# A change to a kernel

A Trainium2 kernel in raw Bass. Each change is traced through the code before it is run; then its result is given, and at the end why.

## The inputs

From the reference program:

~~~python
D_MODEL = 1024
BATCH = 1
SEQ = 128
DEPTH = 1
DEC_BATCH = 1
DEC_SEQ = 512
PAST_LEN = 128
GRID_W = 64
CONV_WIDTH = D_MODEL // 2
DN_HEADS = 4
DN_DK = (D_MODEL // 2) // DN_HEADS
DN_DV = (D_MODEL // 2) // DN_HEADS
DN_KEY = DN_HEADS * DN_DK
DN_VAL = DN_HEADS * DN_DV
CHUNK = 64
D_FF = 2816
N_MOD = 9
EPS = 1e-6
PROJ_DIM = 3 * CONV_WIDTH + 2 * DN_KEY + 2 * DN_VAL + 4 * DN_HEADS
SPLITS = [CONV_WIDTH, 2 * CONV_WIDTH, 3 * CONV_WIDTH,
          3 * CONV_WIDTH + 2 * DN_KEY + DN_VAL,
          3 * CONV_WIDTH + 2 * DN_KEY + 2 * DN_VAL]
kernel_name = "hybrid_conv_gdn_macaron_diffusion_step"
_drawn_inputs = setup_inputs
def setup_inputs(seed: int = 0) -> dict:
    key = jax.random.key(seed)
    ks = jax.random.split(key, 24)
    nrm = lambda k, shape, s: jax.random.normal(k, shape, jnp.float32) * s
    gain = lambda k, shape: 1.0 + 0.02 * jax.random.normal(k, shape, jnp.float32)
    dt = jnp.exp(jax.random.uniform(ks[15], (DEPTH, 2, DN_HEADS), jnp.float32,
                                    np.log(1e-3), np.log(1e-1)))
    return {
        "x_prompt": nrm(ks[0], (BATCH, SEQ, D_MODEL), 1.0),
        "x_sample": nrm(ks[1], (DEC_BATCH, DEC_SEQ, D_MODEL), 1.0),
        "state_dn_fwd": nrm(ks[2], (DEC_BATCH, DEPTH, DN_HEADS, DN_DK, DN_DV), 1.0),
        "state_dn_bwd": nrm(ks[3], (DEC_BATCH, DEPTH, DN_HEADS, DN_DK, DN_DV), 1.0),
        "c": nrm(ks[4], (DEC_BATCH, D_MODEL), 1.0),
        "c_ctx": nrm(ks[5], (D_MODEL,), 1.0),
        "w_ada": nrm(ks[6], (DEPTH, D_MODEL, N_MOD * D_MODEL), 0.5 * D_MODEL ** -0.5),
        "b_ada": nrm(ks[7], (DEPTH, N_MOD * D_MODEL), 0.02),
        "norm_ffn1": gain(ks[8], (DEPTH, D_MODEL)),
        "w_ffn1_in": nrm(ks[9], (DEPTH, D_MODEL, 2 * D_FF), D_MODEL ** -0.5),
        "w_ffn1_out": nrm(ks[10], (DEPTH, D_FF, D_MODEL), D_FF ** -0.5),
        "norm_mix": gain(ks[11], (DEPTH, D_MODEL)),
        "w_mix_in": nrm(ks[12], (DEPTH, D_MODEL, PROJ_DIM), D_MODEL ** -0.5),
        "conv_w": nrm(ks[13], (DEPTH, 3, CONV_WIDTH), 3 ** -0.5),
        "dn_conv_w": nrm(ks[14], (DEPTH, 3, 2 * DN_KEY + DN_VAL), 3 ** -0.5),
        "dn_a_log": jnp.log(jax.random.uniform(ks[16], (DEPTH, 2, DN_HEADS), jnp.float32, 1.0, 16.0)),
        "dn_dt_bias": dt + jnp.log(-jnp.expm1(-dt)),
        "dn_norm": gain(ks[17], (DEPTH, DN_DV)),
        "w_mix_out": nrm(ks[18], (DEPTH, CONV_WIDTH + DN_VAL, D_MODEL), (CONV_WIDTH + DN_VAL) ** -0.5),
        "norm_ffn2": gain(ks[19], (DEPTH, D_MODEL)),
        "w_ffn2_in": nrm(ks[20], (DEPTH, D_MODEL, 2 * D_FF), D_MODEL ** -0.5),
        "w_ffn2_out": nrm(ks[21], (DEPTH, D_FF, D_MODEL), D_FF ** -0.5),
        "norm_final": gain(ks[22], (D_MODEL,)),
    }
def setup_inputs(seed=0):
    import zlib
    import numpy as np
    out = dict(_drawn_inputs(seed))
    spreads = {}
    factors = {'state_dn_bwd': 2.887,
     'norm_ffn1': 8.0,
     'dn_norm': 64.0,
     'norm_ffn2': 21.738,
     'norm_final': 7.935}
    for name, (base, spread) in spreads.items():
        noise = np.random.default_rng([zlib.crc32(name.encode()), seed]).standard_normal(out[name].shape)
        drawn = base * np.exp(spread * noise) if base else spread * noise
        out[name] = __import__('jax').numpy.asarray(drawn.astype(out[name].dtype))
    for name, factor in factors.items():
        out[name] = (out[name] * factor).astype(out[name].dtype)
    return out
~~~

## The kernel

This version passes the check below. Parts that the changes do not touch are left out, as marked.

~~~python
from contextlib import ExitStack
import numpy as np
import concourse.bass as bass
from concourse import mybir
F32 = mybir.dt.float32
F32R = mybir.dt.float32r
BF16 = mybir.dt.bfloat16
ALU = mybir.AluOpType
ACT = mybir.ActivationFunctionType
P = 128
D = 1024
KD = D // P
# ... lines 13 to 24 left out
HEADS = 4
# ... lines 26 to 30 left out
BS = 16
# ... lines 32 to 34 left out
GROUPS_DN = 2 * NC
HPL = BPC * (BS * P + BS)
# ... lines 37 to 43 left out
U_MI = U_F1O + 3 * KD
U_MO = U_MI + 28
# ... lines 46 to 51 left out
A_MI = A_F1O + KD
A_MO = A_MI + 28
# ... lines 54 to 63 left out
def constants():
# ... lines 65 to 82 left out
    out[:, C_SUB:C_ROW] = (np.eye(BS) - np.triu(np.ones((BS, BS)), 1)).reshape(1, -1)
    return out
def hybrid_layer(nc, x_prompt, x_sample, state_f, state_b, c, c_ctx, w_ada, b_ada, norm1, w1i, w1o, norm_mix,
# ... lines 86 to 88 left out
    with ctx:
        sem = lambda name: ctx.enter_context(nc.semaphore(name))
        place = {"at": 16512}
        def sb(name, shape, dt, at=None):
            size = int(np.prod(shape[1:])) * (2 if dt == BF16 else 4)
            if at is None:
                at = place["at"]
                place["at"] += (size + 31) // 32 * 32
            return nc.alloc_sbuf_tensor_at(name, shape, dt, offset=at)
        x = sb("x", [P, KD, T], F32)
        at_h = place["at"]
        h_hi = sb("h_hi", [P, KD, T + 2], F32R)
# ... lines 101 to 106 stand in the diff
        at_wlo = place["at"]
        w_lo = sb("w_lo", [P, 2, KD * P], F32R)
        at_sa = place["at"]
# ... lines 110 to 112 left out
        at_ssq = place["at"]
# ... lines 114 to 124 left out
        ones_t = ones[:, 0:1].to_broadcast([P, P])
# ... lines 126 to 149 left out
        B = 4 * T
# ... lines 151 to 169 left out
        sel = sb("sel", [P, 2, 4, HEADS * BS], F32, at=at_g + 36 * B + 4096)
# ... lines 171 to 185 left out
        DT = per("DT")
        Erow, LTp, QKp, qgp = per("Erow"), per("LTp"), per("QKp"), per("qgp")
        spots = [at_g + 20 * B + 2048 * i for i in range(2)]
# ... lines 189 to 195 stand in the diff
        spots = [at_g + 40 * B + 2048 * i for i in range(4)] + [at_h + 2048 * i for i in range(18)] + \
                [at_g + 8 * B + 2048, at_g + 8 * B + 4096, at_g + 40 * B + 8192, at_g + 8 * B]
        one = lambda name: sb(name, [P, HEADS, P], F32, at=spots.pop(0))
# ... lines 199 to 208 left out
        W = per("W")
# ... lines 210 to 212 left out
        d_lt = nc.dram_tensor("d_lt", [(NC + 1) // 2, 2 * HEADS * HPL], F32).ap()
        d_qk, d_qg, d_ke = keep("d_qk", P * CW), keep("d_qg", P * CW), keep("d_ke", P * CW)
        d_sel = nc.dram_tensor("d_sel", [(NC + 1) // 2, 2 * 4 * P * HEADS * BS], F32).ap()
# ... lines 216 to 218 left out
        def view(t, dims):
            return bass.AP(tensor=t.tensor, offset=t.offset, ap=dims)
# ... lines 221 to 260 left out
        PART = (slice(0, TH), slice(TH, T))
        PARTW = (slice(0, TH), slice(TH, T + 2))
# ... lines 263 to 269 left out
        pk_in, solved = sem("pk_in"), sem("solved")
        in_s = in_x[3:5]
        w_in = [sem(f"w_in{s}") for s in range(2)]
        hi_ready, lo_ready, mm_done = sem("hi_ready"), sem("lo_ready"), sem("mm_done")
# ... lines 274 to 289 left out
        def seq(engine):
            count = [0]
            def link(instruction):
                count[0] += 1
                instruction.then_inc(dve_step, 1)
                engine.wait_ge(dve_step, count[0])
# ... lines 296 to 298 left out
        k_mm, u_read, kk_rdy = sem("k_mm"), sem("u_read"), sem("kk_rdy")
# ... lines 300 to 313 left out
        in_sel, st_sel, SEL_ST = pair("in_sel"), sem("st_sel"), 16 * 8
# ... lines 315 to 352 left out
            c0 = chunk(n, d)
            return d == 0 if c0 == 0 or chunk(n, 0) == chunk(n, 1) else n < (c0 if d else NC - c0)
# ... lines 355 to 361 stand in the diff
                        src[64 * d + m * odd:64 * d + m * odd + m, :, :])
            high = d if part == 2 else 1 - d
            return (view(d_sel[b, part * size + 2 * high * BS * BS:], [[BS * BS, 2], [4 * BS * BS, m // 2], [1, BS * BS]]),
                    src[64 * d + high:64 * d + 2 * m:2, :, :])
        block = ctx.enter_context(nc.Block())
        @block.sync
        def _(sp):
            for t in range(NC):
                src = x_prompt[0] if t == 0 else x_sample[0, (t - 1) * P:t * P, :]
                sp.dma_start(xin[:, t, :], src).then_inc(in_x[t], 16)
            def load_w(u, slot, src, kt, wait=True):
                if wait:
                    sp.wait_ge(lo_ready, u - 1)
                sp.dma_start(w_raw[:, slot, 0:kt * P].rearrange("p (k f) -> p k f", k=kt),
                             src).then_inc(w_in[slot], 16)
# ... lines 377 to 398 left out
            for u in range(2):
                load_w(u, u, w_in_v[0][:, :, u * FF:u * FF + P], KD, wait=False)
# ... lines 401 to 455 left out
            def prep_store(g):
# ... lines 457 to 464 left out
                sp.dma_start(view(d_qk[n, d], [[CW, P], [1, CW]]), QKp[d][:, :, :]).then_inc(st_qk[d], 16)
                if i > 0:
                    sp.wait_ge(qg_rdy[d], i)
# ... lines 468 to 481 stand in the diff
                for part in (0, 2) if b == 0 else range(4):
                    for d in range(2):
                        dst, src = solved_part(b, part, d)
                        sp.dma_start(dst, src).then_inc(st_sel, 16)
            def load_sel(n):
                if n > 1:
                    sp.wait_ge(*q_rdy(n - 2, 1))
                sp.wait_ge(st_sel, SEL_ST * (n // 2 + 1))
                for half in range(2):
                    sp.dma_start(sel[:, n % 2, 2 * half:2 * half + 2, :].rearrange("p a (h c) -> p (a h) c", c=BS),
                                 view(d_sel[n // 2, (2 * half * HEADS * chunks_of(n // 2) + n % 2) * P * BS:],
                                      [[BS, P], [chunks_of(n // 2) * P * BS, 2 * HEADS], [1, BS]])
# ... lines 494 to 499 left out
            for n in range(28):
                col = strip_col(n)
                load_w(U_MI + n, n % 2, w_mi_v[:, :, col:col + P], KD)
                if n == 1:
                    sp.wait_ge(mm_done, U_MI)
# ... lines 505 to 509 left out
                    sp.dma_start(sub["mask"][:, :, :], consts[:, C_SUB:C_SUB + BS * BS].rearrange(
                        "p (a b) -> p a b", a=BS)).then_inc(in_tri, 16)
                    sp.dma_start(gsm["adt"][:, 0:8], a_log.rearrange("a b h -> a (b h)").to_broadcast([P, 8])
                                 ).then_inc(in_tri, 16)
                    sp.dma_start(gsm["adt"][:, 8:16], dt_bias.rearrange("a b h -> a (b h)").to_broadcast([P, 8])
                                 ).then_inc(in_tri, 16)
                g = n - PREP0 - 4
                if 0 <= g < GROUPS_DN:
# ... lines 518 to 530 stand in the diff
                                 ).then_inc(in_lev, 16)
# ... lines 532 to 541 stand in the diff
                    sp.wait_ge(w_mm[d], n - 1)
                sp.wait_ge(st_qk[d], 16 * (3 * NC - 2))
                sp.dma_start(ke[d][:, :, :], view(d_ke[n, d], [[CW, P], [1, CW]])).then_inc(in_ke[d], 16)
            def load_o(n, d):
# ... lines 546 to 548 left out
                sp.dma_start(QK[d][:, :, :], view(d_qk[n, d], [[CW, P], [1, CW]])).then_inc(in_qk[d], 16)
                if n > 0:
                    sp.dma_start(qg[d][:, :, :], view(d_qg[n, d], [[CW, P], [1, CW]])).then_inc(in_qk[d], 16)
# ... lines 552 to 554 left out
            for d in range(2):
                load_ke(1, d)
            sp.wait_ge(tok_tr, 10)
# ... lines 558 to 565 stand in the diff
                load_o(n + 1, 0)
                if n + 2 < NC:
# ... lines 568 to 573 stand in the diff
                for b in range(2):
                    load_w(U_F2I + 2 * i + b, b, w_in_v[1][:, :, bass.ds(P * i + b * FF, P)], KD)
            sp.wait_ge(mm_done, U_F2I)
            load_pair(1, S0[1], 0, pair_cols(NP[1]))
            with sp.Fori(2, NP[1]) as i:
                for b in range(2):
                    load_w(U_F2I + 2 * i + b, b, w_in_v[1][:, :, bass.ds(P * i + b * FF, P)], KD)
            load_pairs(1)
            for b, (k0, k1) in enumerate(KO):
                load_w(U_F2O + 3 * KD + b, b % 2, w_out_v[1][:, k0:k1, P * (KD - 1):P * KD], k1 - k0)
# ... lines 584 to 589 left out
        def _(pe):
            def unit(u, slot, kt, hi, lo, a_slot, start=True, stop=True, k0=0, h_wait=None, wide=True,
                     between=lambda k: None):
                to, part = (accw, PARTW) if wide else (acc, PART)
                pe.wait_ge(lo_ready, u + 1)
# ... lines 595 to 606 left out
            def acc_wait(a_half, slot):
                if not (isinstance(a_half, int) and a_half == 0):
                    pe.wait_ge(acc_free[slot], a_half)
# ... lines 610 to 682 left out
            def first_pair():
# ... lines 684 to 689 left out
                for b in range(2):
                    pe.wait_ge(lo_ready, b + 1)
# ... lines 692 to 714 left out
            def swiglu_in(i, u0, a0, after=(lambda: None, lambda: None)):
                for b in range(2):
                    acc_wait(a0 // 2 + i, b)
# ... lines 718 to 737 left out
            def seven(f, s, q):
                X, Y, Z, W = xyzw[q]
# ... lines 740 to 742 left out
                if early:
                    acc_wait(A_OUT[f] // 2 - 2 + (1 if first else 2), 0)
# ... lines 745 to 751 left out
                if early:
                    acc_wait(A_OUT[f] // 2 - 2 + (1 if first else 2), 1)
# ... lines 754 to 786 left out
            def swiglu_out(u0, a0, g0, g_hi, g_lo, before=lambda j: None, after=lambda j: None, upto=KD):
                for j in range(upto):
                    s = j % 2
                    before(j)
                    acc_wait(a0 // 2 + j // 2, s)
# ... lines 792 to 890 left out
            def first_levels(k):
                if k == 2:
                    level_tr(0, 0)
                if k == 5:
                    acc_wait(A_MO // 2, 0)
                    turn_r(0, 0)
            acc_wait(A_MI // 2, 0)
            unit(U_MI, 0, KD, h_hi, h_lo, 0, h_wait=lambda k: (h_rdy, KD + k + 1))
            sum_squares(1)
            acc_wait(A_MI // 2, 1)
            unit(U_MI + 1, 1, KD, h_hi, h_lo, 1)
            spread(1)
            for n in range(2, 28):
                if n == 2:
                    unit(U_MI + n, 0, KD, h_hi, h_lo, 2)
                else:
                    acc_wait(A_MI // 2 + n // 2, n % 2)
# ... lines 908 to 1000 left out
            def o_spread(i):
# ... lines 1002 to 1008 left out
                for h in range(HEADS):
                    last = pe.transpose(hs(ps[4 + i % 3], h), rc[:, HEADS * i + h:HEADS * i + h + 1].to_broadcast([P, P]),
# ... lines 1011 to 1013 left out
            for n in range(-1, NC):
# ... lines 1015 to 1021 left out
                if n == NC - 1:
                    o_squares(0)
                    for d in range(2):
                        for half in range(2):
                            o_product(n, d, half)
# ... lines 1027 to 1033 stand in the diff
                    turn_r(nx, 0)
                    s_product(n, 1)
                    level_x(nx, 1)
                    o_product(n, 0, 0)
                if more:
# ... lines 1039 to 1043 left out
                        tokens(3)
                    turn_r(nx, 1)
                    if n >= 0:
# ... lines 1047 to 1052 stand in the diff
                    level_tr(nx, 2)
                    if n >= 0:
                        o_product(n, 1, 1)
                    if nx < NC - 1:
                        level_x(nx + 1, 0)
            def pair_tile(k, wait=None, units=(0, 1)):
# ... lines 1059 to 1061 left out
                for s in units:
                    wh, wl = (w[:, s, k * P:k * P + P] for w in (w_hi, w_lo))
                    for n, (w, m) in enumerate(((wh, hi), (wh, lo), (wl, hi))):
# ... lines 1065 to 1069 left out
            def mix_out(j):
                s = 2 if j == 2 else j % 2
                pe.wait_ge(lo_ready, U_MO + j + 1)
# ... lines 1073 to 1081 left out
            pe.wait_ge(lo_ready, U_MO + 2)
# ... lines 1083 to 1097 left out
            for j in range(2, KD):
                if j > 2:
                    acc_wait(A_MO // 2 + j // 2, j % 2)
                mix_out(j)
            acc_wait(A_F2I // 2, 0)
            unit(U_F2I, 0, KD, h_hi, h_lo, 0, h_wait=lambda k: (h_rdy, 2 * KD + k + 1))
            sum_squares(2)
            acc_wait(A_F2I // 2, 1)
            unit(U_F2I + 1, 1, KD, h_hi, h_lo, 1, between=lambda k: spread(2) if k == 3 else None)
            unit(U_F2I + 2, 0, KD, h_hi, h_lo, 2)
            acc_wait(A_F2I // 2 + 1, 1)
# ... lines 1109 to 1122 left out
            def part(u, slot, to, t0, t1, k0, k1, start, stop):
                pe.wait_ge(lo_ready, u + 1)
# ... lines 1125 to 1136 left out
            acc_wait(A_F2O // 2 + 3, 1)
# ... lines 1138 to 1140 left out
            acc_wait(A_F2O // 2 + 4, 0)
# ... lines 1142 to 1152 left out
        def _(act):
# ... lines 1154 to 1240 left out
            def part_hi(f, i, v, src):
                if i < 4:
                    act.wait_ge(*tsum(f, i))
                nc.scalar.activation(v[0][:, :, :], src, ACT.Copy).then_inc(vhi, 1)
# ... lines 1245 to 1259 left out
            def operand_hi(s, p, w, src):
                nc.scalar.activation(w[0][:, :], src, ACT.Copy).then_inc(oh_rdy, 1)
# ... lines 1262 to 1277 left out
            def seven(f, s, q, prep=True, before_c11=lambda: None):
                X, Y, Z, W = xyzw[q]
# ... lines 1280 to 1286 left out
                nc.scalar.activation(p1, X, ACT.Copy).then_inc(act_ev, 1)
# ... lines 1288 to 1299 left out
                nc.scalar.activation(c11, X, ACT.Silu).then_inc(act_ev, 1)
# ... lines 1301 to 1395 left out
            def tok(t):
                act.wait_ge(tok_tr, 2 * t + 1)
                if t == 0:
                    act.wait_ge(st_lt, 16 * NC)
                    for d in range(2):
                        act.wait_ge(st_qk[d], 16 * (3 * NC - 2))
                nc.scalar.activation(ktok[:, t, :], ps[4 if t < 2 else 1][:, :], ACT.Copy).then_inc(tok_evA, 1)
# ... lines 1403 to 1421 left out
            for n in range(28):
# ... lines 1423 to 1439 left out
                if n == 25:
                    act.wait_ge(solved, 1)
                    for part in (1, 3):
                        for d in range(2):
                            dst, src = solved_part(0, part, d)
                            act.dma_start(dst, src).then_inc(st_sel, 16)
# ... lines 1446 to 1507 left out
            def w_out(n):
                act.wait_ge(rc_rdy, 2 * n + 2)
                for d in range(2):
                    p0 = 64 * (1 - d)
                    if n > 0:
                        act.wait_ge(v_mm[d], n)
                    nc.scalar.activation(flat(W[d])[p0:p0 + 64], flat(rc_of(n, 1))[p0:p0 + 64], ACT.Copy).then_inc(wc_rdy, 1)
# ... lines 1515 to 1527 left out
            for n in range(-1, NC):
                nx = n + 1
                if n < NC - 1:
# ... lines 1531 to 1557 left out
                    if n == 3:
                        act.wait_ge(st_sel, 3 * SEL_ST)
# ... lines 1560 to 1576 left out
            act.wait_ge(w_in[0], 16 * ((U_MO + 2) // 2) + 16)
# ... lines 1578 to 1658 left out
        def _(dve):
            link = seq(dve)
            def split_lo(u, slot, kt):
                dve.wait_ge(hi_ready, u + 1)
                nc.vector.tensor_tensor(w_lo[:, slot, 0:kt * P], w_raw[:, slot, 0:kt * P],
                                        w_hi[:, slot, 0:kt * P].bitcast(F32), ALU.subtract).then_inc(lo_ready, 1)
# ... lines 1665 to 1674 left out
            def ada_cols(n, base, blocks):
# ... lines 1676 to 1678 left out
                for b in range(blocks):
                    src = adat[:, b * P:b * P + P].rearrange("p (g i) -> p g i", i=32)
# ... lines 1681 to 1692 left out
            def add_squares(m, k, t0=0, t1=T):
                dve.wait_ge(sq_rdy, NC + KD * (m - 1) + k + 1)
                src = (sa, pn)[k % 2][:, t0:t1]
                if k == 0:
                    nc.vector.tensor_copy(ssq[:, :], src).then_inc(ssq_rdy, 1)
                else:
                    dve.wait_ge(ssq_rdy, KD * (m - 1) + k)
                    nc.vector.tensor_tensor(ssq[:, t0:t1], ssq[:, t0:t1], src, ALU.add).then_inc(ssq_rdy, 1)
# ... lines 1701 to 1746 left out
            def normed(f, k):
                if k > 1:
                    dve.wait_ge(*hf_rdy(f, k - 2))
                nc.vector.tensor_tensor(xn[k % 2][:, :], x[:, k, :], rinv[:, 0:T], ALU.mult).then_inc(vsum, 1)
# ... lines 1751 to 1756 left out
            def unit_scaled(f, i, a_slot):
                dve.wait_ge(mm_done, U_IN[f] + i + 1)
                half = a_slot % 2
# ... lines 1760 to 1768 left out
            def part_lo(f, i, v, src):
                dve.wait_ge(*th_rdy(f, i))
                nc.vector.tensor_tensor(v[1][:, :, :], src, v[0][:, :, :].bitcast(F32), ALU.subtract).then_inc(vlo, 1)
            def sums_of(f, s, q, free):
# ... lines 1773 to 1776 left out
                nc.vector.tensor_tensor(S1[2][:, :], rb[:, 0:HW4], rb[:, HW4:], ALU.add).then_inc(sum_rdy, 1)
# ... lines 1778 to 1786 left out
            def operand_lo(s, p, w, src):
                dve.wait_ge(oh_rdy, 7 * s + (p + 1))
                nc.vector.tensor_tensor(w[1][:, :], src, w[0][:, :].bitcast(F32), ALU.subtract).then_inc(op_rdy, 1)
            def gate_pair(f, s):
# ... lines 1791 to 1795 left out
                nc.vector.tensor_tensor(dst, sa[:, 0:T], pn[:, 0:T], ALU.mult).then_inc(gp_rdy, 1)
            def seven(f, s, q, prep=True, before_c21=lambda: None):
                X, Y, Z, W = xyzw[q]
                raw = raw_of(f, s, q)
                first = isinstance(s, int) and s == S0[f]
                if not first:
                    dve.wait_ge(pr_done, 7 * s)
                    nc.vector.tensor_tensor(c12, u2, xyzw[1 - q][3], ALU.add).then_inc(dve_ev, 1)
# ... lines 1804 to 1813 left out
                nc.vector.tensor_tensor(u2, p1, Y, ALU.add).then_inc(dve_ev, 1)
# ... lines 1815 to 1819 left out
                nc.vector.tensor_tensor(u3, u2, Z, ALU.add).then_inc(dve_ev, 1)
# ... lines 1821 to 1826 left out
                nc.vector.tensor_tensor(c22, u3, W, ALU.add).then_inc(dve_ev, 1)
# ... lines 1828 to 1835 left out
                nc.vector.tensor_tensor(c21, u2, Z, ALU.add).then_inc(dve_ev, 1)
# ... lines 1837 to 1843 left out
            def strassen(f):
# ... lines 1845 to 1888 left out
                nc.vector.tensor_tensor(c12, u2, xyzw[1][3], ALU.add).then_inc(dve_ev, 1)
# ... lines 1890 to 1914 left out
            def column_sum(n):
# ... lines 1916 to 1918 left out
                for i in range(2):
# ... lines 1920 to 1923 left out
                    nc.vector.scalar_tensor_tensor(out=to[:, i, :], in0=raw_at(n)[:, :], scalar=silu_c[:, k, i:i + 1],
                                                   in1=to[:, i, :], op0=ALU.mult, op1=ALU.add).then_inc(ac_rdy, 1)
# ... lines 1926 to 1998 left out
            def gates_first():
# ... lines 2000 to 2010 left out
                for d in range(2):
                    nc.vector.tensor_scalar(G["t3"][:, d], ab4[:, 2 * d + 1], -1.0, None, ALU.mult).then_inc(ab_ev, 1)
# ... lines 2013 to 2036 left out
            def prepare(i, d):
# ... lines 2038 to 2050 left out
                nc.vector.tensor_tensor(flat(QKp[d]), ps[7][:, :], flat(DT[d]), ALU.mult).then_inc(qk_rdy[d], 1)
                if d == 1 and i % 2 == 0:
                    for e in range(2):
                        dve.wait_ge(lt_rdy[e], i + 1)
                    if i == 0:
                        nc.vector.tensor_tensor(flat(LTp[1]), flat(LTp[1]), flat(LTp[0]), ALU.add).then_inc(ls_rdy, 1)
                    else:
                        for e in range(2):
                            nc.vector.tensor_tensor(flat(LTp[e]), flat(LTp[e]), flat(LTp[3 - e]), ALU.add).then_inc(ls_rdy, 1)
            def sub_start(b):
                dve.wait_ge(pk_in, 64 * (b + 1))
                if b == 0:
                    dve.wait_ge(in_tri, TRI_IN)
                u, neg, mask = (sub[n] for n in ("u", "n", "mask"))
                xs = x_of[b]
                half = P // 2
                nc.vector.tensor_tensor(neg[0:half, :, :], u[0:half, :, :], mask[0:half, :, :], ALU.mult)
                nc.vector.tensor_tensor(neg[half:P, :, :], u[half:P, :, :].rearrange("p a b -> p b a"),
                                        mask[half:P, :, :], ALU.mult).then_inc(u_read, 1)
                link(nc.vector.tensor_scalar(xs[:, :, :], mask[:, :, :], 0.0, None, ALU.max))
            def sub_rows(j1, j0, b=0):
                neg, xs, tmp = sub["n"], x_of[b], sub["tmp"]
                for j in range(j1, j0 - 1, -1):
                    w = BS - 1 - j
                    link(nc.vector.tensor_tensor(
# ... lines 2076 to 2085 stand in the diff
                if t == 0:
                    dve.wait_ge(st_lt, 16 * NC)
                    for d in range(2):
                        dve.wait_ge(st_qk[d], 16 * (3 * NC - 2))
                nc.vector.tensor_copy(vtok[:, t, :], ps[5][:, :]).then_inc(tok_evB, 1)
            flat = lambda t: t[:, :, :].rearrange("p h j -> p (h j)")
            def update(n, m):
                dve.wait_ge(tr_mm, 3 * n + m + 1)
                for i, (dst, rdy) in enumerate(((re_of(n, m), re_rdy), (rc_of(n, m), rc_rdy))):
# ... lines 2095 to 2098 left out
                    nc.vector.scalar_tensor_tensor(out=flat(dst), in0=ps[7][:, :], scalar=rows[:, 2 * m + i:2 * m + i + 1],
                                                   in1=flat(dst), op0=ALU.mult, op1=ALU.add).then_inc(rdy, 1)
            def rows_add(n):
                dve.wait_ge(rc_rdy, 2 * n + 1)
                for i, dst in enumerate((re_of(n, 1), rc_of(n, 1))):
                    dve.wait_ge(eq_rdy, 2 * n + i + 1)
                    nc.vector.scalar_tensor_tensor(out=flat(dst), in0=flat(Rc[0]), scalar=rows[:, 3 - i:4 - i],
                                                   in1=flat(dst), op0=ALU.mult, op1=ALU.add).then_inc(e_rdy, 1)
            for n in range(28):
# ... lines 2108 to 2111 left out
                if n == 6:
                    dve.wait_ge(in_tri, TRI_IN)
                    nc.vector.tensor_copy(negb[:, :, :], negf[:, :, :])
                    link(nc.vector.tensor_copy(identb[:, :], ident[:, :]))
                if n == 9:
                    gates_first()
                if 0 <= n - PREP0 - 2 < GROUPS_DN:
# ... lines 2119 to 2121 left out
                if n == 8:
                    dve.wait_ge(ab_mm, 1)
                    for b in range(2):
                        last = nc.vector.tensor_tensor(abt[:, PARTW[b]], ps[4 + b][0:2 * NAB, 0:TH + 2 * b],
                                                       rinv[0:2 * NAB, PARTW[b]], ALU.mult)
                    link(last)
                    for g, t0, t1 in GROUPS:
                        last = nc.vector.tensor_scalar(abt[:, t0:t1], abt[:, t0:t1], abt[:, T + g:T + g + 1], None, ALU.add)
                    last.then_inc(ab_ev, 1)
                if 9 <= n <= PREP0:
                    for t in range(2 * (n - 9), min(2 * (n - 9) + 2, NC)):
                        kt = qkv[:, 4:8, t * P:t * P + P]
# ... lines 2134 to 2150 stand in the diff
                elif n <= 12:
                    dve.wait_ge(pb_rdy, n)
                elif n > Z_0:
# ... lines 2154 to 2159 left out
                if n == 0:
                    split_lo(U_MI + 3, 1, KD)
                elif 1 < n < 26:
                    split_lo(U_MI + n + 2, n % 2, KD)
# ... lines 2164 to 2167 left out
                elif n % 3 == 1:
# ... lines 2169 to 2176 left out
                    for w in (0, 2):
                        for t0, t1, far in ((0, TP, 1), (TP, T, GRID_W)):
                            o = slice(t0 + far, t1) if w == 0 else slice(t0, t1 - far)
                            i = slice(t0, t1 - far) if w == 0 else slice(t0 + far, t1)
                            ins = nc.vector.scalar_tensor_tensor(out=cv[:, o], in0=uu[:, i], scalar=tap[w],
                                                                 in1=cv[:, o], op0=ALU.mult, op1=ALU.add)
                        link(ins)
# ... lines 2184 to 2192 left out
                if n == 20:
                    sub_start(0)
                    sub_rows(BS - 2, 9)
                if n == 21:
                    sub_rows(8, 3)
                if n == 23:
# ... lines 2199 to 2212 stand in the diff
            def o_add(i):
                c0 = ODONE[i]
                dve.wait_ge(osq_rdy, i + 1)
                if i == 0:
                    dve.wait_ge(oq_rdy, HEADS)
                nc.vector.tensor_tensor(osq[i % 3][:, :, :], osq[i % 3][:, :, :], qkv[:, 0:4, c0 * P:c0 * P + P], ALU.add
                                        ).then_inc(oq_rdy, 1)
            def w_add(n):
                dve.wait_ge(tr_mm, 3 * n + 3)
                dve.wait_ge(re_rdy, 2 * n + 2)
                for d in range(2):
                    p0 = 64 * d
                    if n > 0:
                        dve.wait_ge(v_mm[d], n)
                    nc.vector.tensor_tensor(flat(W[d])[p0:p0 + 64], flat(re_of(n, 1))[p0:p0 + 64], ps[7][p0:p0 + 64, :], ALU.add
                                            ).then_inc(wa_rdy, 1)
            def new_v(n, d):
# ... lines 2230 to 2232 left out
                beta4 = G["beta"][:, d, chunk(n, d), :].rearrange("p (h a) -> p h a", a=1).to_broadcast([P, HEADS, P])
                nc.vector.tensor_tensor(VN[d][:, :, :], b3(bank[d][1]), beta4, ALU.mult).then_inc(vn_rdy[d], 1)
# ... lines 2235 to 2249 left out
            def o_out(n, d):
# ... lines 2251 to 2254 left out
                nc.vector.tensor_tensor(dst, dst, b3(bank[d][2]), ALU.add).then_inc(o_read[d], 1)
            dve.wait_ge(in_lev, LEV_IN)
            for n in range(-1, NC):
# ... lines 2258 to 2261 left out
                if n == NC - 1:
                    o_add(1)
                    split_lo(U_MO + 1, 1, KD)
                if more:
# ... lines 2266 to 2268 left out
                        for d in range(2):
                            new_state(n, d)
                    if n >= 0:
# ... lines 2272 to 2287 stand in the diff
                    o_add(2)
# ... lines 2289 to 2307 stand in the diff
                nc.vector.tensor_tensor(yo_lo[:, :, c0 * P:c0 * P + P], ot[:, :, c0 * P:c0 * P + P],
                                        yo_hi[:, :, c0 * P:c0 * P + P].bitcast(F32), ALU.subtract).then_inc(yl_rdy, 1)
            def o_scale(i):
# ... lines 2311 to 2315 left out
                nc.vector.tensor_tensor(oc, oc, b3(ps[4 + i % 3]), ALU.mult).then_inc(on_rdy, 1)
# ... lines 2317 to 2319 left out
            for i in range(EARLY, NC):
# ... lines 2321 to 2323 left out
                last = nc.vector.tensor_tensor(oc, oc, zs[:, :, c0 * P:c0 * P + P], ALU.mult)
            link(last)
            dve.wait_ge(hi_ready, U_MO + 3)
            nc.vector.tensor_tensor(w3_lo[:, :], w_raw[:, 0, :], w3_hi[:, :].bitcast(F32), ALU.subtract
                                    ).then_inc(lo_ready, 1)
# ... lines 2329 to 2384 left out
            def scale_row(i, t):
                dve.wait_ge(r_rdy, 7 + i)
                dve.wait_ge(y_ev, KD + 2 * i)
                nc.vector.tensor_scalar(yo[:, t, :], yo[:, t, :], rfin[:, t:t + 1], None, ALU.mult).then_inc(y_fin, 1)
# ... lines 2389 to 2404 left out
        def _(pool):
            G = gsm
            bc = lambda t, d, c0: t[:, d, c0, :].rearrange("p (h a) -> p h a", a=1).to_broadcast([P, HEADS, P])
            rep = lambda m: m.rearrange("p (a j) -> p a j", a=1).to_broadcast([P, HEADS, P])
            def decayed_qk(n, d):
# ... lines 2410 to 2413 left out
                    pool.wait_ge(st_qk[d], 16 * (3 * n - 2))
                nc.gpsimd.tensor_tensor(qgp[d][:, :, :], qkv[:, 0:4, c0 * P:c0 * P + P], Erow[d][:, :, :], ALU.mult)
# ... lines 2416 to 2421 stand in the diff
            def expand(dst, n, i):
                src = sel[:, n % 2, i, :].rearrange("p (h a c) -> p h a c", h=HEADS, a=1)
                return nc.gpsimd.tensor_tensor(dst[:, :, :].rearrange("p h (b c) -> p h b c", c=BS),
                                               src.to_broadcast([P, HEADS, BPC, BS]), blk4, ALU.mult)
            def mask(n, m):
# ... lines 2427 to 2431 left out
                nc.gpsimd.tensor_tensor(NT[i % 2][:, :, :], LT[:, :, :], rep(lev[:, m, :]), ALU.mult).then_inc(lev_rdy, 1)
            def keys(n):
# ... lines 2434 to 2438 left out
                for d in range(2):
# ... lines 2440 to 2442 left out
                    nc.gpsimd.tensor_tensor(kg[d][:, :, :], kt, bc(G["kgs"], d, chunk(n, d)), ALU.mult
                                            ).then_inc(kg_rdy[d], 1)
            for n in range(NC):
                if n == 0:
                    pool.wait_ge(ls_rdy, NC)
                    mask(0, 0)
# ... lines 2449 to 2451 left out
                expand(Tc0, n, 0).then_inc(lev_rdy, 1)
                if n > 0:
# ... lines 2454 to 2459 stand in the diff
                if n > 0:
                    pool.wait_ge(tt_mm, 2 * n - 1)
# ... lines 2462 to 2469 left out
                mask(n, 1)
                mask(n, 2)
# ... lines 2472 to 2478 left out
            for i in range(EARLY):
                oc = ot[:, :, ODONE[i] * P:ODONE[i] * P + P]
                pool.wait_ge(osq_rdy, i + 1)
                nc.gpsimd.tensor_tensor(oc, oc, zs[:, :, ODONE[i] * P:ODONE[i] * P + P], ALU.mult).then_inc(oz_rdy, 1)
# ... lines 2483 to 2502 left out
~~~

## The check

Each version is built for the chip and then run in the instruction-level simulator with its race detector on. The run must end, and the outputs must be finite and agree with the reference within bounds. A version can fail by a data race, a semaphore race, a deadlock, NaN or inf, wrong values, a read of memory that it has not written, or a refusal by the build. The simulator fills memory that was never written with NaN and refuses most reads of bytes that still belong to an earlier tile. The race detector takes semaphore waits and drains, with what follows from them, as order. Queue order serves between TensorE's matmuls and transposes, except in the row-tile case below; on another engine it does not order a compute instruction's write after an earlier compute instruction's read, whatever the distance. It also counts as data races, when nothing orders them, two engines on one PSUM bank and 32-partition quadrant, reads included; two matmuls from different row tiles of one tiling mode into one bank and quadrant; and two Pool instructions in which different Q7 cores both read or both write the same 16 partitions, the cores being counted from each operand's start partition. A wait on an engine's compute instruction covers its earlier compute instructions. Most reads of SBUF or PSUM bytes last written under another tensor's name are refused, padding included.

## Change 1, to the kernel above

~~~diff
--- before.py
+++ after.py
@@ -101,6 +101,7 @@
         h_lo = sb("h_lo", [P, KD, T + 2], F32R)
         at_g = place["at"]
         place["at"] += 2 * 4 * KF * T
+        at_wraw = place["at"]
         w_raw = sb("w_raw", [P, 2, KD * P], F32)
         at_whi = place["at"]
         w_hi = sb("w_hi", [P, 2, KD * P], F32R)
@@ -189,7 +190,11 @@
         kep = per("kep")
         sub = {name: sb("sub_" + name, [P, BS, BS], F32, at=at_g + 32 * B + 1024 * i)
                for i, name in enumerate(("u", "n", "x", "xt", "tmp", "mask"))}
-        x_of = (sub["x"], sb("sub_x1", [P, BS, BS], F32, at=at_ssq + 1024), sb("sub_x2", [P, BS, BS], F32, at=at_ssq))
+        xx = sb("sub_xx", [P, 2, BS, BS], F32, at=at_ssq)
+        neg2, tmp2 = (sb(n, [P, 2, BS, BS], F32, at=at_wraw + 2048 * i) for i, n in enumerate(("sub_n2", "sub_tmp2")))
+        u_of = (sub["u"], sub["u"], sb("sub_u2", [P, BS, BS], F32, at=at_g + 36 * B + 8192))
+        x_of = (sub["x"], xx[:, 0, :, :], xx[:, 1, :, :])
+        xt_of = (sub["xt"], sub["xt"], sub["u"])
         early = [at_g + 32 * B + 6144, at_g + 32 * B + 8192, at_g + 36 * B + 6144, at_g + 36 * B + 8192]
         Tc0, NTa, LT, Rc0 = (sb(n, [P, HEADS, P], F32, at=at) for n, at in zip(("Tc0", "NTa", "LT", "Rc0"), early))
         LTp += [sb(f"LTk{d}", [P, HEADS, P], F32, at=early[d]) for d in range(2)]
@@ -355,7 +360,7 @@
         ODONE, EARLY = (0, 3, 2, 4, 1), 3
         def solved_part(b, part, d):
             m, size = 16 * chunks_of(b), P * HEADS * BS * chunks_of(b)
-            src = x_of[b] if (part == 0) == (d == 1) else sub["xt"]
+            src = x_of[b] if (part == 0) == (d == 1) else xt_of[b]
             if part < 2:
                 odd = d if part == 0 else 1 - d
                 return (view(d_sel[b, part * size + odd * BS * BS:], [[2 * BS * BS, m], [1, BS * BS]]),
@@ -468,14 +473,14 @@
                     sp.dma_start(view(d_qg[n, d], [[CW, P], [1, CW]]), qgp[d][:, :, :]).then_inc(st_qk[d], 16)
                     sp.dma_start(view(d_ke[n, d], [[CW, P], [1, CW]]), kep[d][:, :, :]).then_inc(st_qk[d], 16)
             def pack(b):
-                if b > 0:
-                    sp.wait_ge(u_read, b)
+                if b == 1:
+                    sp.wait_ge(u_read, 1)
                 sp.wait_ge(st_lt, 16 * (3, NC, NC)[b])
                 m = 16 * chunks_of(b)
                 for d in range(2):
                     for odd in range(2):
                         p0 = 64 * d + m * odd
-                        sp.dma_start(sub["u"][p0:p0 + m, :, :], view(d_lt[b, odd * (BS * P + BS):], [
+                        sp.dma_start(u_of[b][p0:p0 + m, :, :], view(d_lt[b, odd * (BS * P + BS):], [
                             [2 * (BS * P + BS), m], [P, BS], [1, BS]])).then_inc(pk_in, 16)
             def unpack(b):
                 sp.wait_ge(solved, b + 1)
@@ -518,13 +523,13 @@
                     prep_store(g)
                 if g == 5:
                     pack(0)
-                if g == 9:
+                if n == 25:
                     pack(1)
+                    pack(2)
                 if n == 27:
                     unpack(0)
                     load_lt(0)
                     load_sel(0)
-                    pack(2)
                 if n == 18:
                     sp.wait_ge(qn_rdy, NC)
                     sp.dma_start(lev[:, :, :], consts[:, C_LEV:C_LEV + LEVELS * P].rearrange("p (a b) -> p a b", b=P)
@@ -532,10 +537,7 @@
                     sp.dma_start(blk[:, :], consts[:, C_BLK:C_BLK + P]).then_inc(in_lev, 16)
                     sp.dma_start(rows[:, :], consts[:, C_ROW:C_ROW + 8]).then_inc(in_lev, 16)
             w_mo_v = w_mo[0].rearrange("(k p) f -> p k f", p=P)
-            for j in range(2):
-                load_w(U_MO + j, j % 2, w_mo_v[:, :, P * j:P * j + P], KD)
             load_sel(1)
-            unpack(1)
             sp.wait_ge(mm_done, U_MO)
             def load_ke(n, d):
                 if n > 1:
@@ -558,8 +560,10 @@
             for d, state in enumerate((state_f, state_b)):
                 sp.dma_start(Sc[d][:, :, :], state[0, 0].rearrange("h k v -> k h v")).then_inc(in_s[d], 16)
             for n in range(NC - 1):
-                if n == 2:
-                    unpack(2)
+                if n == 0:
+                    unpack(1)
+                    for j in range(2):
+                        load_w(U_MO + j, j % 2, w_mo_v[:, :, P * j:P * j + P], KD)
                 if n + 2 < NC:
                     load_sel(n + 2)
                     load_lt(n + 2)
@@ -568,6 +572,8 @@
                     for d in range(2):
                         load_ke(n + 2, d)
                 load_o(n + 1, 1)
+                if n == 0:
+                    unpack(2)
             for j in range(2, KD):
                 load_w(U_MO + j, j % 2, w_mo_v[:, :, P * j:P * j + P], KD)
             with sp.Fori(0, 2) as i:
@@ -1027,7 +1033,6 @@
                     o_squares(1)
                 if n < 0:
                     tokens(2)
-                    acc_wait(A_MO // 2, 1)
                 elif more:
                     level_tr(nx, 0)
                     s_product(n, 0)
@@ -1047,6 +1052,7 @@
                         w_product(nx, 1, s_of(nx, 1))
                     else:
                         tokens(4)
+                        acc_wait(A_MO // 2, 1)
                     level_x(nx, 2)
                     if n >= 0:
                         o_product(n, 1, 0)
@@ -2076,10 +2082,29 @@
                         tmp[:, 0:w, 0:w], neg[:, j:j + 1, j + 1:BS].to_broadcast([P, w, w]),
                         xs[:, j + 1:BS, j + 1:BS].rearrange("p k i -> p i k"), ALU.mult))
                     link(nc.vector.tensor_reduce(xs[:, j, j + 1:BS], tmp[:, 0:w, 0:w], mybir.AxisListType.X, ALU.add))
+            def both_start():
+                dve.wait_ge(pk_in, 64 * 3)
+                dve.wait_ge(lo_ready, U_MI + 27)
+                mask, half = sub["mask"], P // 2
+                for i in range(2):
+                    u = u_of[i + 1]
+                    nc.vector.tensor_tensor(neg2[0:half, i, :, :], u[0:half, :, :], mask[0:half, :, :], ALU.mult)
+                    last = nc.vector.tensor_tensor(neg2[half:P, i, :, :], u[half:P, :, :].rearrange("p a b -> p b a"),
+                                                   mask[half:P, :, :], ALU.mult)
+                last.then_inc(u_read, 1)
+                nc.vector.tensor_scalar(xx[:, 0, :, :], mask[:, :, :], 0.0, None, ALU.max)
+                link(nc.vector.tensor_scalar(xx[:, 1, :, :], mask[:, :, :], 0.0, None, ALU.max))
+            def both_rows(j1, j0):
+                for j in range(j1, j0 - 1, -1):
+                    w = BS - 1 - j
+                    link(nc.vector.tensor_tensor(
+                        tmp2[:, :, 0:w, 0:w], neg2[:, :, j:j + 1, j + 1:BS].to_broadcast([P, 2, w, w]),
+                        xx[:, :, j + 1:BS, j + 1:BS].rearrange("p b k i -> p b i k"), ALU.mult))
+                    link(nc.vector.tensor_reduce(xx[:, :, j, j + 1:BS], tmp2[:, :, 0:w, 0:w], mybir.AxisListType.X, ALU.add))
             def sub_end(b=0):
-                if b > 0:
-                    dve.wait_ge(st_sel, b * SEL_ST)
-                nc.vector.tensor_copy(sub["xt"][:, :, :], x_of[b][:, :, :].rearrange("p a b -> p b a")
+                if b == 1:
+                    dve.wait_ge(st_sel, SEL_ST)
+                nc.vector.tensor_copy(xt_of[b][:, :, :], x_of[b][:, :, :].rearrange("p a b -> p b a")
                                       ).then_inc(solved, 1)
             def tok(t):
                 dve.wait_ge(tok_tr, 2 * t + 2)
@@ -2134,17 +2159,12 @@
                         dve.wait_ge(k_mm, t + 1)
                         nc.vector.tensor_tensor(kt, kt, ps[4 + t % 2][:, :].rearrange("p (h j) -> p h j", h=HEADS), ALU.mult
                                                 ).then_inc(qn_rdy, 1)
-                if n == 26:
-                    tok(0)
                 if n == 27:
                     dve.wait_ge(in_lev, LEV_IN)
                     update(0, 0)
                     tok(1)
-                    sub_rows(1, 0, 1)
-                    sub_end(1)
+                    both_rows(2, 2)
                     rows_add(0)
-                    sub_start(2)
-                    sub_rows(BS - 2, 11, 2)
                 dve.wait_ge(mm_done, U_MI + n + 1)
                 if n == 0:
                     dve.wait_ge(r_rdy, 4)
@@ -2199,14 +2219,13 @@
                     sub_rows(2, 0)
                     sub_end()
                 if n == 24:
-                    sub_start(1)
-                    sub_rows(BS - 2, 9, 1)
+                    both_start()
+                    both_rows(BS - 2, 9)
                 if n == 25:
-                    sub_rows(8, 4, 1)
+                    tok(0)
+                    both_rows(8, 5)
                 if n == 26:
-                    sub_rows(3, 2, 1)
-                if n == 27:
-                    sub_rows(10, 8, 2)
+                    both_rows(4, 3)
             bank = [[ps[4 * d + i] for i in range(4)] for d in range(2)]
             b3 = lambda t: t[:, :].rearrange("p (h j) -> p h j", h=HEADS)
             s_of = lambda n, d: {0: None, 1: Sc[d], 2: Sa[d], 3: Sc[d], 4: Sa[d]}[n]
@@ -2272,16 +2291,13 @@
                         rows_add(nx)
                     if n < 0:
                         tok(2)
-                        sub_rows(7, 7, 2)
                     update(nx, 1)
                     if n < 0:
                         tok(3)
-                        sub_rows(6, 6, 2)
+                        both_rows(1, 1)
                     else:
                         for d in range(2):
                             v_less(nx, d)
-                        if n < 2:
-                            sub_rows((4, 1)[n], (3, 1)[n], 2)
                 if n > 0 and not o_first(n, 0):
                     o_out(n, 0)
                 if n == NC - 1:
@@ -2289,19 +2305,16 @@
                 if more:
                     if n < 0:
                         tok(4)
+                        both_rows(0, 0)
                     w_add(nx)
                     if n < 0:
-                        sub_rows(5, 5, 2)
+                        sub_end(1)
+                        sub_end(2)
                     if n == 3:
                         split_lo(U_MO, 0, KD)
                         o_add(0)
                 if n > 0 and not o_first(n, 1):
                     o_out(n, 1)
-                if n == 0:
-                    sub_rows(2, 2, 2)
-                if n == 1:
-                    sub_rows(0, 0, 2)
-                    sub_end(2)
             def o_low(i):
                 c0 = ODONE[i]
                 dve.wait_ge(yh_rdy, 4 + i + 1)
@@ -2416,6 +2429,8 @@
                 nc.gpsimd.tensor_tensor(kep[d][:, :, :], qkv[:, 4:8, c0 * P:c0 * P + P], Erow[d][:, :, :], ALU.mult
                                         ).then_inc(qg_rdy[d], 1)
             for g in range(2, GROUPS_DN):
+                if g == GROUPS_DN - 1:
+                    nc.gpsimd.memset(u_of[2][:, :, :], 0.0)
                 decayed_qk(*divmod(g, 2))
             pool.wait_ge(in_lev, LEV_IN)
             blk4 = blk[:, :].rearrange("p (a b c) -> p a b c", a=1, b=BPC).to_broadcast([P, HEADS, BPC, BS])
@@ -2454,6 +2469,8 @@
                     mask(n, 0)
                 if n > 0:
                     pool.wait_ge(tr_mm, 3 * n - 2)
+                if n == 0:
+                    pool.wait_ge(u_read, 2)
                 expand(Rc0, n, 1).then_inc(lev_rdy, 1)
                 if n == 0:
                     pool.wait_ge(y_rdy, 4)
~~~

### Trace

1. Hunks in order.
- `at_wraw` names the offset of `w_raw`.
- `xx` (2048 bytes at `at_ssq`) replaces `sub_x1`/`sub_x2`. `neg2` and `tmp2` lie at `at_wraw` and +2048. `sub_u2` is at `at_g + 36 * B + 8192`. `xt_of[2]` is `sub["u"]`.
- `solved_part` uses `xt_of`.
- `pack` keeps its `u_read` wait for b=1 only. Packs 1 and 2 both run at n=25.
- `unpack(1)` and the U_MO loads move to n=0 of the later SP loop. `unpack(2)` moves to the end of that trip.
- PE's `acc_wait(A_MO // 2, 1)` moves behind `tokens(4)`.
- DVE gains `both_start`/`both_rows`, drops the b=1 and b=2 `sub_rows`, moves `tok(0)` to n=25, and puts both `sub_end`s at n=-1.
- Pool gains a memset of `u_of[2]` and `pool.wait_ge(u_read, 2)` before the first `expand(Rc0, ...)`.

2. Sizes. T=640, NC=5, B=2560, and chunks per batch are 2, 2, 1. `w_raw` slot 0 is 4096 bytes. `neg2` is 2*256*4=2048 bytes and `tmp2` the same, so together they fill slot 0 exactly and leave slot 1 alone. `xx` fits in the 2048 bytes where the two old x tensors lay. `sub_u2` takes 1024 bytes, inside Rc0's 2048 and clear of `sel` (36B+4096 to 36B+6144) and LT (up to 36B+8192).

3. Is slot 0 free when `both_start` writes `neg2`? At n=24 `split_lo(U_MI + n + 2, n % 2, KD)` handles unit U_MI+26 in slot 0. It waits for `hi_ready`, so the ACT read is over. `dve.wait_ge(lo_ready, U_MI + 27)` then covers DVE's own read. Unit 27 uses slot 1. The next writer of slot 0 is `load_w(U_MO, 0, ...)`. Its own wait, lo_ready U_MO-1 = U_MI+27, would not protect `neg2`. It now stands behind `unpack(1)`, whose `sp.wait_ge(solved, b + 1)` needs solved 2, raised by `sub_end(1)` after `both_rows(0, 0)`. That covers every `neg2` and `tmp2` access, and the load refills the slot under the name `w_raw`.

4. Can `pack(2)` race the memset, or read unwritten rows? With m=16 it writes partitions 0-31 and 64-95; the rest come from the memset, under the same name. The memset precedes `decayed_qk(4, 1)`, whose last instruction takes `qg_rdy[1]` to 4. `prep_store(9)` waits `sp.wait_ge(qg_rdy[d], i)` with i=4. Does it come before n=25? It runs at n=PREP0+13. PREP0's value is left out; `range(2 * (n - 9), ...)` finishes five chunks at n=11. PREP0=11 gives n=24, and even 12 gives n=25, where `prep_store(g)` stands before the packs. The order DMA-after-memset follows.

5. pk_in: `pack(0)` brings 64. `pack(1)` waits for u_read 1, which `sub_start(0)` gives after its wait for 64, so later increments cannot meet that wait. Packs 1 and 2 then bring 192 in total, and `both_start` waits for exactly 64*3. Both being in flight does no harm at the full total. Their source `d_lt` is covered by st_lt 80.

6. Does DVE at n=24 hang on a pack at SP n=25? SP's load of unit 25 needs lo_ready U_MI+24, that is unit 23, split at DVE n=21. SP n=26 needs unit 24, split at n=22. The load of unit 26 needed by DVE n=24 follows the packs, and the packs need u_read 1 from DVE n=20. No cycle appears.

7. Recurrence. Rows are 14..9 at n=24, 8..5 at 25, 4..3 at 26, 2 at 27, 1 and 0 at n=-1: all fifteen, once. For j=14, w=1: operands are [P,2,1,1] and the output is [P,2,1]. For j=7, w=8: `neg2[:, :, 7:8, 8:16]` repeats over i, and the rearranged `xx` gives x[8+k, 8+i], the same product as `sub_rows`. For j=0, w=15. Three free dimensions also occur in `expand`'s tensor_tensor. Every row operation is linked. Both start copies of `xx` are covered by the link on the second.

8. `ssq` bytes at n=24: the first kilobyte is now used three units earlier than before. `sum_squares(1)` and `spread(1)` are behind `dve.wait_ge(mm_done, U_MI + n + 1)`. The next writer shown, `add_squares(2, ...)`, comes after the stores of `xx`; ACT's `act.wait_ge(st_sel, 3 * SEL_ST)` at n=3 remains.

9. `sub["u"]` as transposed x for b=2: its last read is in `both_start`, followed by a linked instruction, so `sub_end(2)` writes after it. `sub_end(1)` writes `sub["xt"]` after st_sel 128, which counts four SP and four ACT stores of b=0. `sub_end(2)` needs no such wait, since it writes elsewhere.

10. st_sel: `load_sel(0)` and `load_sel(1)` wait for 128. `unpack(1)` adds 128, then `load_sel(2)` waits for 256 before `unpack(2)` can add. `load_sel(3)` needs 256 and `load_sel(4)` needs 384, both reached. No wait can be met by the wrong batch.

11. SP n=0 waits for solved 2, from DVE n=-1. DVE there needs tok(4), `update(0, 1)` and `w_add(0)`. The keys, chunk-0 `sel` and LT are issued earlier, and `tok_tr` 10 comes from PE `tokens(4)`, which needs nothing later on SP. DVE's first U_MO split is at n=3. ACT's high half of U_MO is in lines left out, so its place cannot be read; no printed line makes it precede what DVE n=-1 needs.

12. Rc0: `pool.wait_ge(u_read, 2)` needs one increment from `sub_start(0)` and one from `both_start`. It orders the expand after both the DMA into `sub_u2` and its read. `update(0, 0)` comes at n=27, after `both_start`, so there is no cycle. The removed u_read 3 has no printed waiter. Who held 36B+8192 before the memset is in lines left out.

13. PE `acc_wait` now follows `tokens(3)`, `turn_r(0, 1)` and `tokens(4)`. Could one of these write slot 1's banks while unit 27's sum is still read? `tok` shows tokens in `ps[1]` and `ps[5]`, and `update` reads `ps[7]`. DVE's tok(2) comes after its n=27 reads. The bank lists and the token waits are left out, so no conflict is shown.

14. `tok(0)` at n=25 keeps its waits. After it in that trip stands only `both_rows(8, 5)`, and the accumulator and U_MI+27 split come earlier, so PE can reach `tokens(0)`.

15. Weighing: no printed line gives a fault. Residual risks are the early write at 36B+8192, the moved `acc_wait`, and ACT's unseen U_MO copy. The riskiest new access is `neg2`/`tmp2` in `w_raw` slot 0, closed by `sp.wait_ge(solved, b + 1)` ahead of the U_MO loads. The forecast is a pass.

Verdict before the run: it passes the check (chance of passing: 72 in 100).

### Result

The version passed the check.

## Why change 1 passed

A near version read memory that it had not written, or went out of bounds:

~~~text
RuntimeError: Attempt to read data for sbuf tensor sub_u2_142 (id: 99) accessed memory that's potentially conflicting with
  - ss_95 (line 97, 
~~~

From that version to this one:

~~~diff
--- before.py
+++ after.py
@@ -524,5 +524,5 @@
                 if g == 5:
                     pack(0)
-                if g == 9:
+                if n == 25:
                     pack(1)
                     pack(2)
@@ -2430,4 +2430,6 @@
                                         ).then_inc(qg_rdy[d], 1)
             for g in range(2, GROUPS_DN):
+                if g == GROUPS_DN - 1:
+                    nc.gpsimd.memset(u_of[2][:, :, :], 0.0)
                 decayed_qk(*divmod(g, 2))
             pool.wait_ge(in_lev, LEV_IN)
~~~

The place most likely to break is the new `sub_u2`, laid over bytes used earlier. `pack(2)` has m = 16·1 = 16, so its DMAs write only partitions 0–31 and 64–95. `both_start` nevertheless reads 0–63 in one instruction and 64–127 in the next. Partitions 32–63 and 96–127 need a writer under that name, and `nc.gpsimd.memset(u_of[2][:, :, :], 0.0)` is that writer.

The near version lacks this line. It also issued both packs at `g == 9` instead of `n == 25`; that move adds no writer of `sub_u2`, and in both places `pack(2)` writes the same partitions. Its message says that a read of `sub_u2` met bytes potentially conflicting with `ss`, which fits the unfilled partitions holding the older tensor's data. The message names no partitions, so that part is likely rather than shown. The deciding rule is the check's: most reads of bytes last written under another name are refused.

The memset stands before the last `decayed_qk`. That call raises `qg_rdy[1]` to 4, and `prep_store(9)` waits for 4 ahead of `pack(2)`, so the zeros cannot overwrite packed rows. `both_start` waits `pk_in` 64·3 = 192. Pool's `expand(Rc0, ...)` over the same bytes waits `u_read` 2.

`neg2` and `tmp2` fill slot 0 of `w_raw` (2·2048 = 4096 bytes). They start after `lo_ready` U_MI + 27 and are kept from the U_MO load by `unpack(1)`'s wait on `solved`. On a chip without the memset, the block inverses of unused partitions would take stale values; whether any reach an output is not run.

The trace in hindsight. The forecast was right. Step 4 decided it: 16 rows per DMA, "the rest come from the memset, under the same name", ordered by `qg_rdy[1]` at 4. Steps 3 and 12 closed other reused bytes. Steps 4, 11, 12 and 13 rested partly on left-out lines: the value of PREP0, ACT's copy of U_MO, the earlier holder of 36B+8192, and the PE bank lists. The near version's message names `ss` as that earlier holder. The pass settles, for the simulator, that the memset does not race it, that the moved `acc_wait` opens no bank conflict, and that the moved U_MO loads make no deadlock.

To carry over. When a scratch tensor moves to bytes with an earlier owner and its DMAs fill only some partitions, compare the partitions written with those each full-width instruction reads. Then check that a fill which also covers the partitions the DMAs write is ordered before the DMAs.
